# A change to a kernel

A Trainium2 kernel in raw Bass. Each change is traced through the code before it is run; then its result is given, and at the end why.

## The inputs

From the reference program:

~~~python
D_MODEL = 1024
BATCH = 1
SEQ = 256
DEPTH = 1
MIX_WIDTH = D_MODEL
POOL_WIDTH = MIX_WIDTH // 2
POOL_WINDOWS = (2, 4, 8, 16)
N_POOL_GROUPS = len(POOL_WINDOWS)
POOL_GROUP_WIDTH = POOL_WIDTH // N_POOL_GROUPS
ATTN_WIDTH = MIX_WIDTH - POOL_WIDTH
HEAD_DIM = 64
N_HEADS = ATTN_WIDTH // HEAD_DIM
IN_WIDTH = POOL_WIDTH + 3 * ATTN_WIDTH + N_HEADS
D_FF = 4 * D_MODEL
BLOCK_Q = 128
LN_EPS = 1e-5
NEG_INF = -1e30
ALPHA = float((2.0 * DEPTH) ** 0.25)
BETA = float((8.0 * DEPTH) ** -0.25)
DEPTH_2 = 2
N_MIXERS = 4
EPS = 1e-6
D_FF_2 = 2816
REL_BUCKETS = 32
REL_MAX_DIST = 2048
REL_HEADS = 8
A_HEADS = 8
A_HEAD_DIM = D_MODEL // A_HEADS
IDX_HEADS = 8
IDX_DIM = 64
TOPK_MAX = 256
Q_BLOCK = 128
A_SPLITS = (D_MODEL, 2 * D_MODEL, 3 * D_MODEL,
            3 * D_MODEL + IDX_HEADS * IDX_DIM,
            3 * D_MODEL + IDX_HEADS * IDX_DIM + IDX_DIM)
A_IN = 3 * D_MODEL + IDX_HEADS * IDX_DIM + IDX_DIM + IDX_HEADS
B_CHUNK = 128
B_HALF = 3 * D_MODEL
B_GROUPS = 8
def setup_inputs(seed=0):
    out = dict(first_inputs(seed))
    for name, value in second_inputs(seed + 1).items():
        if name != "x":
            out[name + "_2"] = value
    return out
def setup_inputs(seed=0):
    import zlib
    import numpy as np
    out = dict(_drawn_inputs(seed))
    spreads = {}
    factors = {'b_b_in_2': 3.995, 'b_ln_g_2': 3.398, 'b_ln_b_2': 8.0, 'b_b_sp_2': 3.303}
    for name, (base, spread) in spreads.items():
        noise = np.random.default_rng([zlib.crc32(name.encode()), seed]).standard_normal(out[name].shape)
        drawn = base * np.exp(spread * noise) if base else spread * noise
        out[name] = __import__('jax').numpy.asarray(drawn.astype(out[name].dtype))
    for name, factor in factors.items():
        out[name] = (out[name] * factor).astype(out[name].dtype)
    return out
~~~

## The kernel

This version passes the check below. Parts that the changes do not touch are left out, as marked.

~~~python
from collections import namedtuple
from contextlib import ExitStack
import numpy as np
import concourse.bass as bass
from concourse import mybir
F32 = mybir.dt.float32
F32R = mybir.dt.float32r
ACT = mybir.ActivationFunctionType
ALU = mybir.AluOpType
AX_X = mybir.AxisListType.X
P = 128
SEQ = 256
TT = SEQ // P
D = 1024
KD = D // P
N = 512
# ... lines 17 to 22 left out
HEADS = 8
# ... lines 24 to 32 left out
BUCKETS, MAX_DIST = 32, 2048
# ... lines 34 to 61 left out
def spread(ap, dims):
    return bass.AP(tensor=ap.tensor, offset=ap.offset, ap=[ap.ap[0]] + dims)
Fused = namedtuple("Fused", "chunks tiles rows s lead start up down gated")
Unit = namedtuple("Unit", "kind m i last to factor wait")
# ... lines 66 to 74 left out
def build(nc, dr):
    with ExitStack() as ctx:
# ... lines 77 to 90 left out
        xt = sb("xt", [P, 2, KD, SEQ], F32R)
# ... lines 92 to 96 left out
        bspb = sb("bspb", [P, 8, P])
        reg = sb("reg", [P, 7168])
        idr = sb("idr", [P, P], F32R)
        idf = sb("idf", [P, P])
        causal = sb("causal", [P, P])
        st = sb("st", [P, 264])
        acc = ctx.enter_context(nc.psum_tensor("acc", [P, 4, N], F32))
        mm = ctx.enter_context(nc.psum_tensor("mm", [P, 2, N], F32))
        tp = ctx.enter_context(nc.psum_tensor("tp", [P, 2, N], F32))
        SQ, RSTD, VAR, MV, BN, WI, PSC, BF, LRSTD = 0, 2, 4, 6, 10, 82, 106, 110, 166
        GAIN, BU = 192, 240
# ... lines 108 to 115 left out
        hi_done, lo_done, slab_used = sem("hi_done"), sem("lo_done"), sem("slab_used")
        const_loaded, half_set, idr_ready = sem("const_loaded"), sem("half_set"), sem("idr_ready")
# ... lines 118 to 127 left out
        FUSED = "unit_ready crossed evac scaled gate_ready hid_ready hi_ready ht_ready acc_ready"
        PROJ = "unit_ready evac"
# ... lines 130 to 142 left out
        at = [0]
        def slabs(n):
            at[0] += n
            return dict(first=at[0] - n, count=n)
        w_in = stage("w_in", PROJ, **slabs(9))
        gates = stage("gates", "z_ready abs_ready exp_ready ln_ready cf_ready nc_hi nc_ready cq_ready rows_ready rows_copied")
        pool = stage("pool", "d_ready d_copied y_ready hi_ready xt_ready")
        att1 = stage("att1", ATT)
        w_out = stage("w_out", "acc_ready", **slabs(4))
        l0 = stage("l0", LAYER)
        mlp = stage("mlp", "unit_ready crossed evac hid_ready hi_ready ht_ready acc_ready", **slabs(4 * (DFF1 // 512)))
# ... lines 154 to 158 left out
        a_out = stage("a_out", "acc_ready", **slabs(4))
# ... lines 160 to 165 left out
        SLABS = at[0]
# ... lines 167 to 173 left out
        def unit_list(stg, parts):
            out, m, ready = [], stg.first, 0
            for kind, dest, step, factor in parts:
                for i in range(1 if kind == "wide" else 2):
                    last = kind == "wide" or i == 1
                    ready += not last
                    out.append(Unit(
                        kind=kind, m=m, i=i, last=last, to=None if dest is None else dest + i * step,
                        factor=factor,
                        wait=(slab_used, m + (1 if kind == "wide" else 2)) if last
                        else (stg.unit_ready, ready)))
                m += 1 if kind == "wide" else 2
            assert m == stg.end
            return out
        IN_UNITS = unit_list(w_in, [("tokens", V1, N, None), ("wide", 0, 0, None), ("turned", QT1, N, DH1 ** -0.5),
                                    ("turned", KT1, N, None), ("tokens", U1, N, None)])
        A_UNITS = unit_list(a_in, [("tokens", V2, D, None), ("wide", 0, 0, None), ("turned", None, 0, None),
                                   ("turned", QT2, N, None), ("turned", QT2 + D, N, None),
                                   ("turned", KT2, N, None), ("turned", KT2 + D, N, None),
                                   ("tokens", V2 + N, D, None)])
# ... lines 194 to 199 stand in the diff
        GROUPS = [(t, hh) for t in range(TT) for hh in range(2)]
        ptf, att = hlf[:, 0, :], hlf[:, 1, :]
        nc_hi, nc_lo = ht[0:HEADS, 0, 1, 2, :], ht[0:HEADS, 0, 1, 3, :]
        def scores_of(g):
            pair = acc[:, 2 * (g % 2):2 * (g % 2) + 2, :].rearrange("p b (i n) -> p (b i) n", i=2)
            return pair[:, :, 0:P * (GROUPS[g][0] + 1)]
        forget = acc[:, :, :].rearrange("p b (i n) -> p (b i) n", i=2)
        forget_tile1 = vec[:, :, :].rearrange("p r (i n) -> p (r i) n", n=SEQ)
        def half_of(head):
            return 64 * (head % 4 // 2), (2 * (head // 4) + head % 2) * SEQ
# ... lines 210 to 217 left out
        def acc_done(eng, src, ready, last):
            if last:
                eng.wait_ge(slab_used, src.end)
            else:
                eng.wait_ge(src.acc_ready, ready)
        def unit_done(eng, stg, f, c, i):
            if i == 0:
                eng.wait_ge(stg.unit_ready, c + 1)
            else:
                eng.wait_ge(slab_used, f.up[c] + 2)
# ... lines 228 to 247 left out
        def slab_half(w, m, half):
            return w[:, m, half * D:(half + 1) * D]
# ... lines 250 to 273 left out
        def _(pq):
# ... lines 275 to 282 left out
            def power(n, value, eps, t, ready, base=0, to=LRSTD):
                pq.wait_ge(ready, base + t + 1)
                steps[0] += 1
                nc.gpsimd.tensor_scalar(st[:, VAR + t:VAR + t + 1], st[:, value:value + 1], eps, None,
                                        ALU.add).then_inc(pool_step, 1)
                pq.wait_ge(pool_step, steps[0])
                nc.gpsimd.tensor_tensor(st[:, to + t:to + t + 1], st[:, VAR + t:VAR + t + 1],
# ... lines 290 to 295 left out
            pq.dma_start(causal[:, :], dr["causal"]).then_inc(const_loaded, 16)
            for place, name in ((reg[0:BUCKETS, BUCK:BUCK + DISTS], "buckets"),
                                (reg[0:BUCKETS, REL:REL + HEADS], "rel_table"),
                                (reg[:, POOLW:POOLW + 4 * P], "pool_w"),
                                (st[:, PSC:PSC + 4], "pool_scale"),
                                (st[0:HEADS, BF:BF + 1], "b_f"),
# ... lines 302 to 305 left out
            pq.wait_ge(gates.z_ready, 1)
# ... lines 307 to 309 left out
            pq.dma_start(dr["table"], reg[0:HEADS, TABLE:TABLE + DISTS]).then_inc(table_stored, 16)
# ... lines 311 to 322 left out
            pq.dma_start(tables, bass.AP(tensor=table.tensor, offset=table.offset,
                                         ap=[[0, P], [1, HEADS * DISTS]])).then_inc(tables_stored, 16)
            b_sp = dr["b_sp"]
            pq.dma_start(bspb[:, :, :].rearrange("p g n -> p (g n)"),
# ... lines 327 to 336 left out
            pq.dma_start(htf[:, :].rearrange("p (i n) -> p i n", i=HEADS),
                         bass.AP(tensor=tables.tensor, offset=tables.offset + P - 1,
                                 ap=[[HEADS * DISTS - 1, P], [DISTS, HEADS], [1, SEQ]]))\
# ... lines 340 to 376 left out
        def _(act):
            def hi(m):
                act.wait_ge(raw_loaded[m % RAW], 16 * (m // RAW + (m % RAW == 2)))
                if m >= RING:
                    act.wait_ge(slab_used, m - RING + 1)
                nc.scalar.activation(whi[:, m % RING, :], raw[:, m % RAW, :], ACT.Copy).then_inc(hi_done, 1)
            splits = Splits(hi, SLABS)
            def tp_to_xt(ready, g, k, t, done):
                act.wait_ge(ready, g + 1)
                nc.scalar.activation(xt[:, 0, k:k + 4, t * P:(t + 1) * P], by_head(tp[:, g % 2, :]),
                                     ACT.Copy).then_inc(done, 1)
            def xt_hi(n, g):
                j, t = n.order[g]
                act.wait_ge(n.tp_ready, n.groups + g + 1)
                to, src = xt[:, 0, 4 * j:4 * j + 4, t * P:(t + 1) * P], by_head(acc[:, 2 * t + j, :])
                if n.gain is None:
                    ins = nc.scalar.activation(to, src, ACT.Copy)
                else:
                    for k in range(4):
                        at = n.gain + 4 * j + k
# ... lines 397 to 418 left out
            def rb_copy(n):
                act.wait_ge(n.row_ready, n.rows + 1)
                nc.scalar.activation(rb[:, :], acc[:, 0, 0:SEQ], ACT.Copy).then_inc(n.rb_ready, 1)
            def fused(stg, f, n, gate):
                def crossed(c, i):
# ... lines 424 to 427 left out
                    nc.scalar.activation(halves_of(unit_buf(c, i)), pair[:, :, SEQ:N], ACT.Copy)\
                      .then_inc(stg.crossed, 1)
                def hidden_hi(c, i):
                    act.wait_ge(stg.hid_ready, 2 * c + i + 1)
                    if f.gated:
                        to, src = ht[:, c % 2, 0, i, :], unit_buf(c, i)[:, 0:SEQ]
                    else:
                        to = ht[:, c % 2, 0, 2 * i:2 * i + 2, :].rearrange("p q n -> p (q n)")
                        src = unit_buf(c, i)
                    nc.scalar.activation(to, src, ACT.Copy).then_inc(stg.hi_ready, 1)
# ... lines 438 to 468 left out
            def gelu_gate(c, i):
                for b in range(2):
                    act.wait_ge(mixb.scaled, 4 * c + 2 * i + b + 1)
                    x, at = unit_buf(c, i)[:, b * SEQ:(b + 1) * SEQ], BU + 4 * c + 2 * i + b
                    ins = nc.scalar.activation(x, x, ACT.Gelu_apprx_tanh, bias=st[:, at:at + 1])
                ins.then_inc(mixb.gate_ready, 1)
            def attention(a, tiles, base, end, between=None):
# ... lines 476 to 488 left out
                def turned(g):
                    if g >= 2:
                        act.wait_ge(a.pv_ready, g)
                    for kb in range(GROUPS[g][0] + 1):
                        n = key_blocks(g) + kb
                        act.wait_ge(a.tp_ready, n + 1)
                        nc.scalar.activation(ptf[:, place_of(g) + kb * N:place_of(g) + (kb + 1) * N],
                                             tp[:, n % 2, :], ACT.Copy).then_inc(a.pt_ready, 1)
# ... lines 497 to 530 left out
            for i, ks in enumerate(PIECES):
                act.wait_ge(piece_loaded[i], 32)
                nc.scalar.activation(x_part(0, ks), x_piece(ks), ACT.Copy).then_inc(x_hi, 1)
                nc.scalar.activation(w_piece(whi, ks), w_piece(raw, ks), ACT.Copy)\
                  .then_inc(hi_done if ks[-1] % 4 == 3 else piece_hi, 1)
            act.wait_ge(raw_loaded[2], 16)
            for b in range(2):
                nc.scalar.activation(slab_half(whi, 2, b), slab_half(raw, 2, b), ACT.Copy)\
# ... lines 539 to 542 left out
            nc.scalar.activation(idr[:, :], idf[:, :], ACT.Copy).then_inc(idr_ready, 1)
            for n, u in enumerate(IN_UNITS):
                if n == GATE_UNIT + 2:
                    z, e = reg[0:HEADS, GZ:GZ + SEQ], reg[0:HEADS, GE:GE + SEQ]
                    act.wait_ge(gates.z_ready, 1)
                    nc.scalar.activation(e, z, ACT.Abs).then_inc(gates.abs_ready, 1)
                    act.wait_ge(gates.abs_ready, 1)
                    nc.scalar.activation(e, e, ACT.Exp, scale=-1.0).then_inc(gates.exp_ready, 1)
                    act.wait_ge(gates.exp_ready, 1)
                    nc.scalar.activation(e, e, ACT.Ln, bias=1.0).then_inc(gates.ln_ready, 1)
                if n == GATE_UNIT + 3:
# ... lines 554 to 562 stand in the diff
                    act.wait_ge(pool.y_ready, g // 2 + 1)
                    nc.scalar.activation(xt[:, 0, g, :], mm[:, g // 2, g % 2 * SEQ:(g % 2 + 1) * SEQ], ACT.Copy,
                                         scale=st[:, PSC + g:PSC + g + 1]).then_inc(pool.hi_ready, 1)
            attention(att1, WIDTH // P, WIDTH // P, w_in.end, pooled)
            norm(n0, squares=False)
            fused(mlp, f_mlp, None, lambda c, i: None)
            norm(n1)
            fused(ffa, f_ffa, n1, silu_gate(ffa))
            norm(n2)
            def relus(g):
# ... lines 573 to 590 left out
            for n, u in enumerate(B_UNITS):
# ... lines 592 to 594 left out
                v = reg[:, u.to:u.to + N]
# ... lines 596 to 602 left out
            for j, to, done in ((0, VAR + 1, first_sum), (1, SQ + 1, n7.sq_ready)):
                act.wait_ge(n7.sum_ready, n7.groups + j + 3)
                nc.scalar.activation(reg[:, JUNK + j * N:JUNK + (j + 1) * N], h[:, 1, j * N:(j + 1) * N], ACT.Square,
                                     scale=D ** -0.5, accum_out=st[:, to:to + 1]).then_inc(done, 1)
# ... lines 607 to 609 left out
            nc.scalar.activation(x, x, ACT.Copy, scale=st[:, RSTD + 1:RSTD + 2]).then_inc(xn_ready_act, 1)
        @block.vector
        def _(dve):
            steps = [0]
            def step(ins):
# ... lines 615 to 622 left out
            def half(t, j):
# ... lines 624 to 632 left out
            def layer_sum(src, t, j):
                acc_done(dve, src, (2 if src is w_out else 1) + t, (t, j) == (1, 1))
                step(nc.vector.scalar_tensor_tensor(half(t, j), half(t, j), ALPHA, acc[:, 2 * t + j, :],
                                                    ALU.mult, ALU.add))
                step(nc.vector.bn_stats(st[:, BN + 6 * j:BN + 6 * j + 6], half(t, j)))
# ... lines 638 to 640 left out
            def layer_rest(l, n, t, v):
# ... lines 642 to 644 left out
                for j in range(2):
                    step(nc.vector.scalar_tensor_tensor(half(t, j), half(t, j), st[:, MV + 2 * t:MV + 2 * t + 1],
                                                        vec_of(v, N, j * N), ALU.subtract, ALU.mult))
                dve.wait_ge(l.rstd_ready, t + 1)
                for j in range(2):
                    ins = nc.vector.scalar_tensor_tensor(
                        half(t, j), half(t, j), st[:, LRSTD + t:LRSTD + t + 1], vec_of(v + 1, N, j * N),
                        ALU.mult, ALU.add)
                    ins.then_inc(n.sum_ready, 1)
            def rms(n, t, v):
# ... lines 655 to 657 left out
                for j in range(2):
                    nc.vector.scalar_tensor_tensor(xn_tile(t)[:, j * N:(j + 1) * N], half(t, j),
                                                   st[:, RSTD + t:RSTD + t + 1], vec_of(v, N, j * N),
                                                   ALU.mult, ALU.mult).then_inc(xn_ready, 1)
            def add_acc(n, src, g, factor, ready, last):
                j, t = n.order[g]
                acc_done(dve, src, ready, last)
                nc.vector.scalar_tensor_tensor(half(t, j), acc[:, 2 * t + j, :],
                                               st[:, RSTD + t:RSTD + t + 1] if factor is None else factor, half(t, j),
                                               ALU.mult, ALU.add).then_inc(n.sum_ready, 1)
            def xt_lo(n, g):
                j, t = n.order[g]
                dve.wait_ge(n.hi_ready, n.groups + g + 1)
                place = slice(4 * j, 4 * j + 4), slice(t * P, (t + 1) * P)
                to, hi = xt[:, 1, place[0], place[1]], xt[:, 0, place[0], place[1]]
                src = by_head(acc[:, 2 * t + j, :])
                if n.gain is None:
                    ins = nc.vector.tensor_tensor(to, src, hi, ALU.subtract)
                else:
                    for k in range(4):
                        at = n.gain + 4 * j + k
                        ins = nc.vector.scalar_tensor_tensor(to[:, k, :], src[:, k, :], st[:, at:at + 1],
# ... lines 680 to 703 left out
            def fused(stg, f, n, unit):
                def taken(c, i):
                    dve.wait_ge(stg.crossed, 2 * c + i + 1)
                    pair = pair_of(stg, i)
                    nc.vector.tensor_tensor(halves_of(unit_buf(c, i)), pair[:, :, 0:SEQ],
                                            halves_of(unit_buf(c, i)), ALU.add).then_inc(stg.evac, 1)
# ... lines 710 to 714 left out
                def hidden_lo(c, i):
                    dve.wait_ge(stg.hi_ready, 2 * c + i + 1)
                    if f.gated:
                        x = unit_buf(c, i)[:, 0:SEQ]
                        hi, to = ht[:, c % 2, 0, i, :], ht[:, c % 2, 1, i, :]
                    else:
                        x = unit_buf(c, i)
                        hi, to = (ht[:, c % 2, part, 2 * i:2 * i + 2, :].rearrange("p q n -> p (q n)")
                                  for part in range(2))
                    nc.vector.tensor_tensor(to, x, hi, ALU.subtract).then_inc(stg.ht_ready, 1)
# ... lines 725 to 787 left out
            def normalize_v(c, t):
# ... lines 789 to 799 left out
                step(nc.vector.scalar_tensor_tensor(x, x, st[:, MV + 2 * t:MV + 2 * t + 1], gain,
                                                    ALU.subtract, ALU.mult))
                nc.vector.scalar_tensor_tensor(x, x, st[:, LRSTD + t:LRSTD + t + 1], shift, ALU.mult, ALU.add)\
                  .then_inc(vln.done, 1)
            def attention(a, width, tiles, base, end, post, between, filler):
                def maxima(g):
                    t, hh = GROUPS[g]
# ... lines 807 to 812 left out
                    step(nc.vector.tensor_reduce(mx, s, AX_X, ALU.max))
                    if a is att1:
                        cq = st[:, CQ + 8 * t + 4 * hh:CQ + 8 * t + 4 * hh + 4]
                        step(nc.vector.tensor_tensor(mx, mx, cq, ALU.add))
# ... lines 817 to 819 left out
                def scaled(g):
                    dve.wait_ge(a.pv_ready, g + 1)
                    r = RS + 4 * g
                    step(nc.vector.reciprocal(st[:, REC:REC + 4], st[:, r:r + 4]))
                    if g == 2:
                        dve.wait_ge(a.xtp_ready, tiles // 4)
                    hh = GROUPS[g][1]
                    nc.vector.tensor_tensor(by_head(att[:, hh * 4 * width:(hh + 1) * 4 * width]),
                                            by_head(mm[:, g % 2, 0:4 * width]),
                                            spread(st[:, REC:REC + 4], [[1, 4], [0, width]]), ALU.mult)\
# ... lines 830 to 834 left out
                if a is att1:
                    maxima(0)
                    maxima(1)
                    evacuate(w_in, len(IN_UNITS) - 2, IN_UNITS[-2])
# ... lines 839 to 868 left out
            def evacuate(stg, n, u):
                dve.wait_ge(*u.wait)
                if u.kind == "wide" and stg is w_in:
                    nc.vector.tensor_scalar(reg[0:HEADS, GZ:GZ + SEQ], mm[0:HEADS, n % 2, 0:SEQ],
                                            st[0:HEADS, BF:BF + 1], None, ALU.add).then_inc(gates.z_ready, 1)
                    return
                if u.kind == "wide":
                    dve.wait_ge(n2.rb_ready, n2.rows + 1)
                    nc.vector.tensor_copy(reg[64:64 + HEADS, SEL:SEL + SEQ], mm[64:64 + HEADS, n % 2, 0:SEQ])\
                      .then_inc(idx.wi_copied, 1)
                    for half in range(2):
                        ins = nc.vector.tensor_tensor(reg[64 * half:64 * half + 64, KI:KI + SEQ],
# ... lines 881 to 884 left out
                to = hid[:, u.i * N:(u.i + 1) * N] if queries else reg[:, u.to:u.to + N]
                if stg is a_in and u.kind == "tokens":
                    if n < 2:
                        dve.wait_ge(n2.rstd_ready, n2.tiles + u.i + 1)
                    ins = nc.vector.tensor_scalar(to, mm[:, n % 2, :], st[:, RSTD + u.i:RSTD + u.i + 1], None,
                                                  ALU.mult)
                elif stg is a_in:
                    ins = nc.vector.tensor_tensor(halves_of(to), halves_of(mm[:, n % 2, :]),
                                                  spread(rb[:, :], [[0, 2], [1, SEQ]]), ALU.mult)
                elif u.factor is None:
                    ins = nc.vector.tensor_copy(to, mm[:, n % 2, :])
                else:
                    ins = nc.vector.tensor_scalar(to, mm[:, n % 2, :], u.factor, None, ALU.mult)
                ins.then_inc(stg.evac, 1)
                if stg is a_in and n == GATE_UNIT + 1:
                    dve.wait_ge(idx.wi_turned, 1)
                    for t in range(TT):
                        step(nc.vector.tensor_scalar(st[:, WI + 8 * t:WI + 8 * t + 8], tp[:, 0, 8 * t:8 * t + 8],
                                                     st[:, RSTD + t:RSTD + t + 1], HEADS ** -0.5,
# ... lines 904 to 923 left out
            step(nc.vector.memset(reg[0:HEADS, ONES:ONES + SEQ], 1.0))
            for n, u in enumerate(IN_UNITS[:-2]):
                splits.upto(u.m + (3 if n < 2 else 4))
                if n == GATE_UNIT:
                    dve.wait_ge(small_loaded, 7 * 16)
                evacuate(w_in, n, u)
                if n > 0 and n != GATE_UNIT + 2:
                    splits.upto(u.m + RING - 1)
                if n == GATE_UNIT + 2:
                    z, e = reg[0:HEADS, GZ:GZ + SEQ], reg[0:HEADS, GE:GE + SEQ]
                    cf = reg[0:HEADS, CF:CF + SEQ]
                    dve.wait_ge(gates.ln_ready, 1)
                    step(nc.vector.scalar_tensor_tensor(z, z, 0.0, e, ALU.min, ALU.subtract))
                    step(nc.vector.tensor_tensor_scan(cf, reg[0:HEADS, ONES:ONES + SEQ], z, 0.0,
                                                      ALU.mult, ALU.add))
                    nc.vector.tensor_scalar(reg[0:HEADS, NCF:NCF + SEQ], cf, -1.0, None, ALU.mult)\
                      .then_inc(gates.cf_ready, 1)
                    dve.wait_ge(gates.nc_hi, 1)
                    nc.vector.tensor_tensor(nc_lo, reg[0:HEADS, NCF:NCF + SEQ], nc_hi, ALU.subtract)\
                      .then_inc(gates.nc_ready, 1)
# ... lines 944 to 960 stand in the diff
                step(nc.vector.tensor_tensor(s, s, rows[:, 4 * hh:4 * hh + 4, :], ALU.add))
            def pooled():
                evacuate(w_in, len(IN_UNITS) - 1, IN_UNITS[-1])
                for p in range(2):
                    dve.wait_ge(pool.d_ready, p + 1)
                    nc.vector.tensor_copy(htf[:, p * N:(p + 1) * N], mm[:, p, :]).then_inc(pool.d_copied, 1)
                for g in range(4):
                    dve.wait_ge(pool.hi_ready, 2 * (g // 2) + 2)
                    nc.vector.scalar_tensor_tensor(xt[:, 1, g, :], mm[:, g // 2, g % 2 * SEQ:(g % 2 + 1) * SEQ],
# ... lines 970 to 976 left out
            attention(att1, DH1, WIDTH // P, WIDTH // P, w_in.end, forget_and_mask, pooled, first_sums)
# ... lines 978 to 987 left out
            def index(g):
                t, hh = GROUPS[g]
# ... lines 990 to 992 left out
                for i in range(4):
                    rel = hlf[:, g % 2, i * keys:(i + 1) * keys]
                    w = WI + 8 * t + 4 * hh + i
                    if hh == 0 and i == 0:
                        step(nc.vector.tensor_scalar(score, rel, st[:, w:w + 1], 0.0, ALU.mult, ALU.add))
                    elif i < 3:
                        step(nc.vector.scalar_tensor_tensor(score, rel, st[:, w:w + 1], score,
                                                            ALU.mult, ALU.add))
                    else:
                        nc.vector.scalar_tensor_tensor(score, rel, st[:, w:w + 1], score, ALU.mult, ALU.add)\
                          .then_inc(idx.rel_used, 1)
                        dve.wait_ge(idx.rel_used, g + 1)
            def select(t, part):
                keys = P * (t + 1)
                score, sel = reg[:, SCORE:SCORE + keys], reg[:, SEL + t * SEQ:SEL + t * SEQ + keys]
                if part == 0:
                    diagonal = reg[:, SCORE + keys - P:SCORE + keys]
                    step(nc.vector.tensor_tensor(diagonal, diagonal, causal[:, :], ALU.add))
                for r in range(TOPK // 16):
                    step(nc.vector.max(out=st[:, TOP:TOP + 8], in_=score))
                    step(nc.vector.match_replace(out=score, in_to_replace=st[:, TOP:TOP + 8],
# ... lines 1014 to 1016 left out
                step(nc.vector.tensor_scalar(sel, score, TAKEN / 2, MASKED, ALU.is_gt, ALU.mult))
                diagonal = reg[:, SEL + t * SEQ + keys - P:SEL + t * SEQ + keys]
                step(nc.vector.tensor_tensor(diagonal, diagonal, causal[:, :], ALU.add))
            for n, u in enumerate(A_UNITS[:-2]):
# ... lines 1021 to 1023 left out
                if n > 0:
                    splits.upto(u.m + (RING - (n in (GATE_UNIT, QI_UNIT - 1)) if n < LAST_A - 3 else 2))
# ... lines 1026 to 1030 left out
            def bias_and_select(g, s):
                t, hh = GROUPS[g]
                keys = P * (t + 1)
                bias = htf[:, :].rearrange("p (i n) -> p i n", i=HEADS)[:, 4 * hh:4 * hh + 4, SEQ - keys:SEQ]
                step(nc.vector.scalar_tensor_tensor(s, s, DH2 ** -0.5, bias, ALU.mult, ALU.add))
                sel = reg[:, SEL + t * SEQ:SEL + t * SEQ + keys]
                step(nc.vector.tensor_tensor(s, s, spread(sel, [[0, 4], [1, keys]]), ALU.add))
# ... lines 1038 to 1045 left out
            def stats(n):
                u = B_UNITS[n]
                dve.wait_ge(b_in.gelu_ready, n + 1)
                at = BN + 36 * u.i + 6 * (n // 2)
                return nc.vector.bn_stats(st[:, at:at + 6], reg[:, u.to:u.to + N])
            for n, u in enumerate(B_UNITS):
# ... lines 1052 to 1055 left out
                nc.vector.scalar_tensor_tensor(reg[:, u.to:u.to + N], mm[:, n % 2, :],
                                               st[:, RSTD + u.i:RSTD + u.i + 1],
                                               vec_of(4 + n // 4, N, (n // 2 % 2) * N), ALU.mult, ALU.add)\
# ... lines 1059 to 1062 left out
            step(stats(len(B_UNITS) - 1))
# ... lines 1064 to 1075 left out
            for j in range(2):
                add_acc(n7, ffd, 2 + j, None, 2, j == 1)
                dve.wait_ge(n7.sum_ready, n7.groups + 3 + j)
                if j == 0:
                    step(nc.vector.tensor_tensor(xn_tile(1)[:, 0:N], half(1, 0), vec_of(11, N, 0), ALU.mult))
                else:
                    nc.vector.tensor_tensor(xn_tile(1)[:, N:D], half(1, 1), vec_of(11, N, N), ALU.mult)\
# ... lines 1083 to 1087 left out
        def _(pe):
# ... lines 1089 to 1098 left out
            def row(m, k, half):
                return [w[:, m % RING, k * D + half * N:k * D + (half + 1) * N] for w in (whi, wlo)]
            def wide(m, k, start, n):
                return [w[:, m % RING, k * SEQ + start:k * SEQ + start + n] for w in (whi, wlo)]
            def token_part(bank, m, t, ks, ready=None, release=False):
                for k in ks:
                    if k % 4 == 0:
                        pe.wait_ge(lo_done, m + k // 4 + 1)
                    ins = product(mm[:, bank, :], x_tile(k, t), col(m + k // 4, k % 4), k == 0, k == KD - 1)
                    if release and k % 4 == 3:
                        ins.then_inc(slab_used, 1)
                if ready is not None:
# ... lines 1111 to 1117 stand in the diff
                    elif n - 2 == GATE_UNIT:
                        pe.wait_ge(gates.z_ready, 1)
                    else:
                        pe.wait_ge(stg.evac, n - 2)
                if u.kind == "tokens":
                    token_unit(n % 2, u.m, u.i, u.last, stg.unit_ready)
                elif u.kind == "turned":
                    for j in range(2):
                        if j == 1 and middle is not None:
                            middle()
                        for k in range(KD):
                            if k % 4 == 0:
                                pe.wait_ge(lo_done, u.m + k // 4 + 1)
                            ins = product(mm[:, n % 2, j * SEQ:(j + 1) * SEQ],
                                          col(u.m + k // 4, k % 4, (2 * u.i + j) * P, P), x_all(k),
# ... lines 1133 to 1138 stand in the diff
                    for k in range(KD):
                        if stg is w_in and k == 0:
                            pe.wait_ge(piece_lo, parts + 1)
                        elif k == (4 if stg is w_in else 0):
                            pe.wait_ge(lo_done, u.m + 1)
                        ins = product(mm[:, n % 2, 0:SEQ], wide(u.m, k, 0, P), x_all(k), k == 0, k == KD - 1)
                    ins.then_inc(slab_used, 1)
            def out_part(stg, t, j, half):
                n = stg.end - stg.first
                m = stg.first + j
                pe.wait_ge(lo_done, m + 1)
                for k in range(2):
                    ins = product(acc[:, 2 * t + half, :], x_tile(2 * j + k, t), row(m, k, half),
                                  j == 0 and k == 0, j == n - 1 and k == 1)
                return ins
            def out_slab(stg, t, j):
# ... lines 1155 to 1158 left out
                for k in range(2):
                    for half in range(2):
                        ins = product(acc[:, 2 * t + half, :], x_tile(2 * j + k, t), row(m, k, half),
                                      j == 0 and k == 0, j == n - 1 and k == 1)
                        if t == 0 and j == n - 1 and k == 1:
                            ins.then_inc(stg.acc_ready, 1)
                if t == 1:
                    ins.then_inc(slab_used, 1)
            def turn_group(n, g):
                j, t = n.order[g]
                pe.wait_ge(n.sum_ready, n.groups + g + 1)
                for k in range(4):
                    ins = nc.tensor.transpose(acc[:, 2 * t + j, k * P:(k + 1) * P],
                                              h[:, t, (4 * j + k) * P:(4 * j + k + 1) * P], idf[:, :])
                ins.then_inc(n.tp_ready, 1)
            def x_ready(n, j, t):
                pe.wait_ge(n.xt_ready, n.groups + n.order.index((j, t)) + 1)
            def turn_rstd(n):
                pe.wait_ge(n.rstd_ready, n.tiles + TT)
                for t in range(TT):
                    ins = nc.tensor.transpose(acc[:, 0, t * P:(t + 1) * P],
                                              spread(st[:, RSTD + t:RSTD + t + 1], [[0, P]]), idf[:, :])
                ins.then_inc(n.row_ready, 1)
            def token_pair(n, stg, units):
# ... lines 1183 to 1185 left out
                turn_group(n, 3)
# ... lines 1187 to 1189 left out
                token_part(0, u.m, 0, range(4, KD), stg.unit_ready)
                x_ready(n, 1, 1)
                token_part(1, u.m, 1, range(4, KD), release=True)
            def fused(stg, f, norm, following=None):
# ... lines 1194 to 1198 left out
                def across(out, m, at, ks):
                    def both_parts():
                        for k in ks:
                            w = col(m + k // 4, k % 4, at, P)
                            ins = nc.tensor.matmul(halves_of(out), w[0], xt[:, :, k, :], start=k == 0,
                                                   stop=k == KD - 1)
                        return ins
                    def high_part():
                        for k in ks:
                            w = col(m + k // 4, k % 4, at, P)
# ... lines 1209 to 1216 left out
                def across_tile(out, m, at, t, ks=range(KD)):
                    tile = slice(t * P, (t + 1) * P)
                    both = halves_of(out)[:, :, tile]
                    for k in ks:
                        if k % 4 == 0:
                            pe.wait_ge(lo_done, m + k // 4 + 1)
                        w = col(m + k // 4, k % 4, at, P)
                        if k < KD - 1:
# ... lines 1225 to 1230 left out
                def up(c, i):
# ... lines 1232 to 1236 left out
                    for b in range(2):
                        for part in range(2):
                            ins = across(bank(i, b), f.up[c], at_of(i, b), range(4 * part, 4 * part + 4))
                            if i == 1 and b == 1:
                                ins.then_inc(slab_used, 1)
                    if i == 0:
                        ins.then_inc(stg.unit_ready, 1)
                def up_by_half():
# ... lines 1245 to 1247 left out
                    turn_group(norm, 3)
                    across(bank(0, 1), f.up[0], at_of(0, 1), range(4))
                    across(bank(1, 0), f.up[0], at_of(1, 0), range(4))
                    across(bank(1, 1), f.up[0], at_of(1, 1), range(4)).then_inc(slab_used, 1)
                    x_ready(norm, 1, 0)
                    x_ready(norm, 1, 1)
                    across(bank(0, 0), f.up[0], at_of(0, 0), range(4, KD))
                    across(bank(0, 1), f.up[0], at_of(0, 1), range(4, KD)).then_inc(stg.unit_ready, 1)
                    across(bank(1, 0), f.up[0], at_of(1, 0), range(4, KD))
                    across(bank(1, 1), f.up[0], at_of(1, 1), range(4, KD)).then_inc(slab_used, 1)
                def up_by_tile():
# ... lines 1259 to 1262 left out
                    turn_group(norm, 2)
                    across_tile(bank(1, 1), f.up[0], at_of(1, 1), 0)
                    turn_group(norm, 3)
# ... lines 1266 to 1272 left out
                    ins.then_inc(slab_used, 2)
                def down(c, q, t, half):
# ... lines 1275 to 1277 left out
                    return product(acc[:, 2 * t + half, :], [ht[:, c % 2, part, q, t * P:(t + 1) * P] for part in range(2)],
                                   row(m, q % 2, half), c == 0 and q == 0, c == last and q == f.tiles - 1)
                def downs(c, i):
                    for q in [i] if f.gated else [2 * i, 2 * i + 1]:
# ... lines 1282 to 1284 left out
                        if i == 1:
                            ins.then_inc(slab_used, 1)
                        if stg is mixb and q == 2 * i + (c == 0):
                            spatial(c + 1, i)
                def tail_by_half():
                    rest = [(c, q) for c in ((last - 1, last) if f.gated else (last,)) for q in range(f.tiles)]
                    for c, q in rest:
                        for t in range(TT):
                            ins = down(c, q, t, 0)
                            if (c, q) == rest[-1]:
                                ins.then_inc(stg.acc_ready, 1)
# ... lines 1296 to 1299 left out
                    ins.then_inc(stg.acc_ready, 1)
                    turn_group(following, 1)
                    for n, (c, q) in enumerate(rest):
# ... lines 1303 to 1305 left out
                        if q % 2 == 1:
                            ins.then_inc(slab_used, 1)
                def tail_by_tile():
# ... lines 1309 to 1312 left out
                    ins.then_inc(stg.acc_ready, 1)
                    for c, q in rest:
                        ins = down(c, q, 1, 0)
                    ins.then_inc(stg.acc_ready, 1)
                    for n, (c, q) in enumerate(rest):
# ... lines 1318 to 1320 left out
                        if q % 2 == 1:
                            ins.then_inc(slab_used, 1)
                def tail_at_end():
                    rest = [(c, q) for c in (last - 1, last) for q in range(f.tiles)]
                    for c, q in rest:
                        for half in range(2):
                            ins = down(c, q, 0, half)
                    ins.then_inc(stg.acc_ready, 1)
                    for c, q in rest:
                        ins = down(c, q, 1, 0)
                    ins.then_inc(stg.acc_ready, 1)
                    for c, q in rest:
                        ins = down(c, q, 1, 1)
                        if q % 2 == 1:
                            ins.then_inc(slab_used, 1)
# ... lines 1336 to 1347 left out
                by_half = following is not None and following.order is BY_HALF
# ... lines 1349 to 1359 left out
                elif following is None:
# ... lines 1361 to 1363 left out
            def attention(a, score, value, width, out, between, filler, following, v_ready):
                tiles = HEADS * width // P
                def scores(g):
                    t, hh = GROUPS[g]
                    if g >= 2:
                        pe.wait_ge(a.p_ready, g - 1)
                    for i in range(4):
                        ins = score(scores_of(g)[:, i, :], t, 4 * hh + i, P * (t + 1))
                    ins.then_inc(a.sc_ready, 1)
                def turn_probs(g):
                    t, hh = GROUPS[g]
# ... lines 1375 to 1386 left out
                def values(g):
                    t, hh = GROUPS[g]
# ... lines 1389 to 1392 left out
                    for i in range(4):
                        for kb in range(t + 1):
                            p = place_of(g) + kb * N + i * P
                            ins = nc.tensor.matmul(mm[:, g % 2, i * width:(i + 1) * width], ptf[:, p:p + P],
                                                   value(kb, 4 * hh + i), start=kb == 0, stop=kb == t)
# ... lines 1398 to 1411 left out
                if a is att1:
# ... lines 1413 to 1438 left out
                    out_part(out, 1, 2, 0)
                    out_part(out, 1, 3, 0).then_inc(out.acc_ready, 1)
                    turn_group(following, 0)
                    out_part(out, 1, 2, 1).then_inc(slab_used, 1)
                    turn_group(following, 1)
                    out_part(out, 1, 3, 1).then_inc(slab_used, 1)
# ... lines 1445 to 1454 left out
                filler(lambda: turn_att(0))
                turn_probs(2)
                pe.wait_ge(a.xt_ready, tiles // 4)
                out_slab(out, 0, 0)
                values(2)
                turn_probs(3)
                out_slab(out, 0, 1)
                values(3)
                out_slab(out, 0, 2)
# ... lines 1464 to 1481 stand in the diff
                pe.wait_ge(x_lo, i + 1)
                if ks[-1] % 4 == 3:
                    pe.wait_ge(lo_done, ks[-1] // 4 + 1)
                else:
                    parts += 1
                    pe.wait_ge(piece_lo, parts)
                for t in range(TT):
                    for k in ks:
                        ins = product(mm[:, t, :], x_tile(k, t), col(k // 4, k % 4), k == 0, k == KD - 1)
                    if t == 0 and ks[-1] == KD - 1:
# ... lines 1492 to 1508 stand in the diff
                    pe.wait_ge(w_in.evac, n - 2)
                token_part(n % 2, IN_UNITS[n].m, t, range(4 * part, 4 * part + 4),
                           w_in.unit_ready if (t, part) == (0, 1) else None, t == 1)
            pool_unit(0, 0)
            pe.wait_ge(small_loaded, 7 * 16)
            nc.tensor.matmul(tp[0:HEADS, 1, 0:DISTS], reg[0:BUCKETS, REL:REL + HEADS],
                             reg[0:BUCKETS, BUCK:BUCK + DISTS], start=True, stop=True).then_inc(table_ready, 1)
            pe.wait_ge(gates.cf_ready, 1)
            pe.wait_ge(const_loaded, 32)
            for t in range(TT):
                ins = nc.tensor.transpose(tp[:, 0, 8 * t:8 * t + 8], reg[0:HEADS, CF + t * P:CF + (t + 1) * P],
# ... lines 1520 to 1526 stand in the diff
                                        reg[r:r + 64, KT1 + c:KT1 + c + keys], start=True, stop=True)
            def pooled():
                pe.wait_ge(bands_loaded, 16)
                pe.wait_ge(w_in.evac, len(IN_UNITS) - 1)
                band = h[:, :, :].rearrange("p t d -> p (t d)")
                def banded(out, t, kind, g, first, last):
                    b = (4 * kind + g) * P
                    return nc.tensor.matmul(out, reg[:, U1 + t * N + g * P:U1 + t * N + (g + 1) * P],
                                            band[:, b:b + P], start=first, stop=last)
# ... lines 1536 to 1550 left out
            attention(att1, score1, lambda kb, head: reg[:, V1 + kb * N + head * DH1:
                                                         V1 + kb * N + (head + 1) * DH1],
                      DH1, w_out, pooled, None, n0, lambda g: None)
            pe.wait_ge(idr_ready, 1)
            fused(mlp, f_mlp, n0, n1)
            fused(ffa, f_ffa, n1, n2)
            def index_scores(g):
                t, hh = GROUPS[g]
# ... lines 1559 to 1563 left out
                for i in range(4):
                    head = 4 * hh + i
                    r, c = half_of(head)
# ... lines 1567 to 1572 left out
            for n, u in enumerate(A_UNITS[:-2]):
                if n >= 2:
                    project(a_in, n, u, (lambda: index_scores(0)) if n == QI_UNIT + 1 else None)
                if n == GATE_UNIT + 1:
                    pe.wait_ge(idx.wi_copied, 1)
                    for t in range(TT):
                        ins = nc.tensor.transpose(tp[:, 0, 8 * t:8 * t + 8],
                                                  reg[64:64 + HEADS, SEL + t * P:SEL + (t + 1) * P],
                                                  idf[64:64 + HEADS, 64:64 + HEADS])
# ... lines 1582 to 1586 left out
            def score2(out, t, head, keys):
                c = head * SEQ
                return nc.tensor.matmul(out, reg[:, QT2 + c + t * P:QT2 + c + (t + 1) * P],
                                        reg[:, KT2 + c:KT2 + c + keys], start=True, stop=True)
            def v_tile0():
                project(a_in, LAST_A - 1, A_UNITS[LAST_A - 1])
            def v_tile1(turn):
# ... lines 1594 to 1598 left out
                token_part(LAST_A % 2, u.m, u.i, range(4, KD), release=True)
            def v_ready(g):
                pe.wait_ge(a_in.evac, LAST_A + (g >= 2))
            attention(att2, score2, lambda kb, head: reg[:, V2 + kb * D + head * DH2:
                                                         V2 + kb * D + (head + 1) * DH2],
# ... lines 1604 to 1608 left out
            for n, u in enumerate(B_UNITS):
                if n >= 2:
                    project(b_in, n, u)
# ... lines 1612 to 1627 left out
def bands():
    s, to = np.arange(P)[:, None], np.arange(P)[None, :]
    out = np.zeros((P, 3, len(WINDOWS), P), np.float32)
    for g, w in enumerate(WINDOWS):
        back = to - s
        near = (back >= 0) & (back < w)
        out[:, 0, g] = near / np.minimum(to + 1, w) - (back == 0)
# ... lines 1635 to 1637 left out
def bucket_rows():
    d = np.maximum(SEQ - 1 - np.arange(DISTS), 0)
    half = BUCKETS // 2
    far = np.log(np.maximum(d, 1).astype(np.float32) / np.float32(half)) / np.float32(np.log(MAX_DIST / half))
    bucket = np.where(d < half, d, np.minimum(half + (far * np.float32(half)).astype(np.int32), BUCKETS - 1))
    return (np.arange(BUCKETS)[:, None] == bucket[None, :]).astype(np.float32)
def kernel(**inputs):
# ... lines 1645 to 1647 left out
    x, w_in, w_mix = a["x"][0], a["w_in"][0], a["a_w_in_2"][0]
    q = WIDTH
    fout = 4 * WIDTH
    gate = np.zeros((D, P), w_in.dtype)
    gate[:, :HEADS] = w_in[:, fout:fout + HEADS]
    qi, ki = 3 * D, 3 * D + HEADS * DI
    key = w_mix[:, ki:ki + DI]
    index = np.concatenate([key, w_mix[:, ki + DI:ki + DI + HEADS]], 1)
# ... lines 1656 to 1662 left out
    def paired(w, start):
        heads = start + np.arange(HEADS * 64).reshape(2, 2, 2, 64)
        return column_slabs(w, heads.transpose(0, 2, 1, 3).reshape(-1))
    slabs = np.concatenate(
        [cols(w_in, 3 * q), wide_slab(gate), paired(w_in, q), paired(w_in, 2 * q), cols(w_in, 0),
# ... lines 1668 to 1684 left out
    s, to = np.arange(P)[None, :], np.arange(P)[:, None]
# ... lines 1686 to 1712 left out
~~~

## The check

Each version is built for the chip and then run in the instruction-level simulator with its race detector on. The run must end, and the outputs must be finite and agree with the reference within bounds. A version can fail by a data race, a semaphore race, a deadlock, NaN or inf, wrong values, a read of memory that it has not written, or a refusal by the build. The simulator fills memory that was never written with NaN and refuses most reads of bytes that still belong to an earlier tile.

## Change 1, to the kernel above

~~~diff
--- before.py
+++ after.py
@@ -194,6 +194,7 @@
         B_UNITS = unit_list(b_in, [("tokens", VB + c * N, HALF_B, None) for c in range(HALF_B // N)])
         LAST_A = len(A_UNITS) - 1
         GATE_UNIT = 2
+        FIRST_PICK = 5
         QI_UNIT = 4
         INDEX_AFTER = {4: 0, 5: 1, 8: 2, 9: 3}
         SELECT_AFTER = {6: (0, 0), 7: (0, 1), 9: (1, 0), 10: (1, 1)}
@@ -554,9 +555,10 @@
                     act.wait_ge(gates.cf_ready, 1)
                     nc.scalar.activation(nc_hi, reg[0:HEADS, NCF:NCF + SEQ], ACT.Copy).then_inc(gates.nc_hi, 1)
                 if n == GATE_UNIT + 4:
-                    act.wait_ge(gates.rows_ready, 1)
-                    nc.scalar.activation(forget_tile1[:, :, 0:P], forget[:, :, 0:P], ACT.Copy)\
-                      .then_inc(gates.rows_copied, 1)
+                    for hh in range(2):
+                        act.wait_ge(gates.rows_ready, hh + 1)
+                        nc.scalar.activation(forget_tile1[:, 4 * hh:4 * hh + 4, 0:P], forget[:, 4 * hh:4 * hh + 4, 0:P],
+                                             ACT.Copy).then_inc(gates.rows_copied, 1)
                 splits.upto(u.m + RING)
             def pooled():
                 for g in range(4):
@@ -944,17 +946,20 @@
                     splits.upto(u.m + RING - 1)
                 if n == GATE_UNIT + 3:
                     dve.wait_ge(const_loaded, 32)
-                    dve.wait_ge(gates.rows_copied, 1)
-                    for to, at in ((bspb[:, :, :], 0), (forget_tile1[:, :, P:SEQ], P)):
-                        nc.vector.tensor_tensor(to, forget[:, :, at:at + P], spread(causal[:, :], [[0, HEADS], [1, P]]),
-                                                ALU.add).then_inc(gates.rows_copied, 1)
+                    for hh in range(2):
+                        dve.wait_ge(gates.rows_copied, 3 * hh + 1)
+                        heads = slice(4 * hh, 4 * hh + 4)
+                        for to, at in ((bspb[:, heads, :], 0), (forget_tile1[:, heads, P:SEQ], P)):
+                            nc.vector.tensor_tensor(to, forget[:, heads, at:at + P],
+                                                    spread(causal[:, :], [[0, 4], [1, P]]), ALU.add)\
+                              .then_inc(gates.rows_copied, 1)
                 if n == len(IN_UNITS) - 3:
                     dve.wait_ge(table_ready, 1)
                     nc.vector.tensor_copy(reg[0:HEADS, TABLE:TABLE + DISTS], tp[0:HEADS, 1, 0:DISTS])\
                       .then_inc(table_copied, 1)
                     dve.wait_ge(gates.cq_ready, 1)
                     step(nc.vector.tensor_copy(st[:, CQ:CQ + 16], tp[:, 0, 0:16]))
-            dve.wait_ge(gates.rows_copied, 3)
+            dve.wait_ge(gates.rows_copied, 6)
             def forget_and_mask(g, s):
                 t, hh = GROUPS[g]
                 rows = (bspb, forget_tile1)[t]
@@ -1111,7 +1116,7 @@
                     ins.then_inc(ready, 1)
             def token_unit(bank, m, t, last, ready):
                 token_part(bank, m, t, range(KD), None if last else ready, last)
-            def project(stg, n, u, middle=None):
+            def project(stg, n, u, middle=None, within=None):
                 if n >= 2:
                     if stg is not w_in or n - 2 < GATE_UNIT:
                         pe.wait_ge(stg.evac, n - 1)
@@ -1133,6 +1138,8 @@
                                           k == 0, k == KD - 1)
                             if u.last and j == 1 and k % 4 == 3:
                                 ins.then_inc(slab_used, 1)
+                            if within is not None:
+                                within(KD * j + k)
                     if not u.last:
                         ins.then_inc(stg.unit_ready, 1)
                 else:
@@ -1464,18 +1471,17 @@
                 turn_att(1)
                 out_slab(out, 0, 3)
                 pe.wait_ge(a.xt_ready, tiles // 4 + 1)
-                for half in range(2):
-                    for j in range(2):
-                        ins = out_part(out, 1, j, half)
-                        if half == 1:
-                            ins.then_inc(slab_used, 1)
+                out_part(out, 1, 0, 0)
+                out_part(out, 1, 1, 0)
                 pe.wait_ge(a.xt_ready, tiles // 2)
+                out_part(out, 1, 2, 0)
                 turn_group(following, 0)
+                out_part(out, 1, 3, 0).then_inc(out.acc_ready, 1)
                 turn_group(following, 1)
-                out_part(out, 1, 2, 0)
-                out_part(out, 1, 3, 0).then_inc(out.acc_ready, 1)
+                out_part(out, 1, 0, 1).then_inc(slab_used, 1)
+                out_part(out, 1, 1, 1).then_inc(slab_used, 1)
+                turn_group(following, 2)
                 out_part(out, 1, 2, 1).then_inc(slab_used, 1)
-                turn_group(following, 2)
                 out_part(out, 1, 3, 1).then_inc(slab_used, 1)
             parts = 0
             for i, ks in enumerate(PIECES):
@@ -1492,17 +1498,21 @@
                         ins.then_inc(w_in.unit_ready, 1)
                 if ks[-1] % 4 == 3:
                     ins.then_inc(slab_used, 1)
+            def forget_row(step):
+                head = step - FIRST_PICK
+                if not 0 <= head < HEADS:
+                    return
+                if head == 0:
+                    pe.wait_ge(gates.nc_ready, 1)
+                    pe.wait_ge(idr_ready, 1)
+                pick = spread(idr[0:HEADS, head:head + 1], [[0, P]])
+                nc.tensor.matmul(forget[:, head, :], pick, nc_hi, start=True, stop=False)
+                ins = nc.tensor.matmul(forget[:, head, :], pick, nc_lo, start=False, stop=True)
+                if head % 4 == 3:
+                    ins.then_inc(gates.rows_ready, 1)
             for n, u in enumerate(IN_UNITS[:-2]):
                 if n >= 2:
-                    project(w_in, n, u)
-                if n == GATE_UNIT + 3:
-                    pe.wait_ge(gates.nc_ready, 1)
-                    pe.wait_ge(idr_ready, 1)
-                    for head in range(HEADS):
-                        pick = spread(idr[0:HEADS, head:head + 1], [[0, P]])
-                        nc.tensor.matmul(forget[:, head, :], pick, nc_hi, start=True, stop=False)
-                        ins = nc.tensor.matmul(forget[:, head, :], pick, nc_lo, start=False, stop=True)
-                    ins.then_inc(gates.rows_ready, 1)
+                    project(w_in, n, u, within=forget_row if n == GATE_UNIT + 4 else None)
             def pool_unit(t, part):
                 n = len(IN_UNITS) - 2 + t
                 if part == 0:
@@ -1520,7 +1530,7 @@
                                           idf[0:HEADS, 0:HEADS])
             ins.then_inc(gates.cq_ready, 1)
             pe.wait_ge(w_in.evac, len(IN_UNITS) - 3)
-            pe.wait_ge(gates.rows_copied, 3)
+            pe.wait_ge(gates.rows_copied, 6)
             def score1(out, t, head, keys):
                 r, c = half_of(head)
                 return nc.tensor.matmul(out, reg[r:r + 64, QT1 + c + t * P:QT1 + c + (t + 1) * P],
~~~

### Trace

1. The hunks in order.
 - Constant: `FIRST_PICK = 5` is added.
 - ACT, n = 6: one copy of `forget` columns 0:P into `forget_tile1` becomes two copies of four heads. `rows_ready` is awaited at 1 and 2, and `rows_copied` is incremented twice.
 - DVE, n = 5: two adds become four, behind waits `rows_copied` 1 and 4. The closing wait goes from 3 to 6.
 - PE `project`: a `within` callback in the "turned" branch.
 - PE attention tail: the `out_part` and `turn_group` calls for tile 1 are reordered, touching acc banks 0 to 3, `slab_used` and `acc_ready`.
 - PE main loop: the forget matmuls move from after unit 5 into unit 6, with `rows_ready` incremented twice.
 - PE: the wait before the scores goes from 3 to 6.

2. Unit numbering. `IN_UNITS` gives n = 0, 1 tokens (m = 0), n = 2 wide (m = 2), n = 3, 4 for QT1 (m = 3), n = 5, 6 for KT1 (m = 5), n = 7, 8 for U1 (m = 7). `GATE_UNIT + 4` is 6, which lies in `IN_UNITS[:-2]` and is "turned", so the callback does run. Calls carry `KD * j + k` = 0..15. Steps 0 to 4 return, step 5 is head 0, step 8 (j = 1, k = 0) is head 3, step 12 is head 7, and steps 13 to 15 return. All eight heads are written, and `head % 4 == 3` gives `rows_ready` 1 and 2.

3. Does the callback disturb the projection? Unit 6 accumulates in mm bank 0, while `forget[:, head, :]` lies in acc bank head // 2. The Trainium skill's PSUM page says a first matmul clears the written bits of its own 2 KiB bank only, so mm's open group keeps its bits. Heads 0 and 1 share acc bank 0, but head 0's pair is complete before head 1 starts, and clearing bits leaves data. `forget_row` has its own `ins`, so the `slab_used` increments on steps 11 and 15 stay on the projection's products. Closed.

4. Operands. `pick`, `nc_hi` and `nc_lo` are the same as before, with `nc_ready` and `idr_ready` waited at head 0. Slices `4 * hh:4 * hh + 4` of `forget` and `forget_tile1` are [P, 4, 128]; `bspb[:, heads, :]` is [P, 4, 128]; `spread(causal[:, :], [[0, 4], [1, P]])` matches. Each DVE add has one PSUM input and one SBUF input. Legal.

5. Can PE stall inside unit 6 in a cycle? At step 5 it needs `nc_ready`, which DVE issues at its n = 4 after ACT's `nc_hi` at ACT's n = 5. DVE's n = 4 needs unit 4, done earlier on PE. ACT's n = 5 needs `cf_ready` from DVE, and before it only splits up to slab 2 + RING, whose `slab_used` 3 comes from unit 2. No dependence on unit 6.
 DVE at n = 5 now waits for head 3, which is inside unit 6. Unit 6 needs `evac` 4 (units 0, 1, 3, 4, all evacuated before DVE's n = 5) and `lo_done` 6 and 7. Unit 5 reads the same slabs 5 and 6 and had to finish before `evacuate(w_in, 5, ...)` returned, so both low halves exist. ACT at n = 6 has passed its n = 5 splits, which need at most `slab_used` 5, from unit 4. Neither blocked engine owes PE anything for steps 5 to 12. No cycle.

6. `rows_copied` is incremented by two engines. Could DVE's wait at 4 be met by the wrong increments? Before DVE's second pass the increments possible are ACT hh = 0, ACT hh = 1 and DVE's two from hh = 0: four in all, so 4 requires every one. For the wait at 1, DVE has issued none, and ACT's second follows its first in a FIFO queue, so 1 is ACT's first. ACT's second may land before or after DVE's two, but no wait uses 2 or 3. The final 6 requires all six. Closed.

7. PSUM banks during the overlap. After `rows_ready` 1, ACT reads banks 0 and 1 while PE writes heads 4 to 7 in banks 2 and 3. DVE hh = 0 reads banks 0 and 1 only after ACT's copy completed. ACT hh = 1 then reads banks 2 and 3, after `rows_ready` 2, possibly beside DVE on 0 and 1. DVE hh = 1 follows ACT hh = 1 through the wait at 4. No two engines share a bank. PE's scores overwrite acc only after `rows_copied` 6. The destinations are disjoint too: ACT writes columns 0:P of `forget_tile1`, DVE P:SEQ.

8. Attention tail. The att1 branch prints its own ending, so this one serves att2, with tiles = 8 * 128 / 128 = 8. `xt_ready` waits are at 3 and 4. `out_part(out, 1, 0, 0)` and `(1, 1, 0)` read `x_tile` 0 to 3 of tile 1 after 3; the j = 2, 3 parts read tiles 4 to 7 after 4. Each bank still sees j = 0, 1, 2, 3: bank 2 gets 0, 1, 2, 3 with start at j = 0 and stop at j = 3, and bank 3 likewise.

9. Do the transposes overwrite open sums? The order of `following` is not printed. The removed text had `turn_group(following, 1)` before bank 2 or 3 was finished, so group 1 must be in tile 0: banks 0 and 1 for groups 0 and 1. It also had group 2 before `(1, 3, 1)`, so group 2 is (0, 1), bank 2. In the new order group 0 goes while bank 2 is open and group 1 after bank 2 is complete; neither touches banks 2 or 3. Group 2 comes after `acc_ready` reached 3, so DVE can read bank 2 and raise `sum_ready`, while bank 3 is still accumulating. Safe.

10. Does ACT's `xt_hi` overwrite `xt` too soon? Group 2's copy writes `xt[:, 0, 0:4, P:2P]`, which the j = 0, 1 parts of tile 1 read. Their last readers, `(1, 0, 1)` and `(1, 1, 1)`, now run later but still before `turn_group(following, 2)`. The skill's PSUM page says matmuls complete in program order, so `tp_ready` follows them. The remaining `(1, 2, 1)` and `(1, 3, 1)` read rows 4 to 7, belonging to group 3, which is turned later. Groups 0 and 1 write tile 0's columns, finished with `out_slab(out, 0, 3)`. Closed.

11. Slab release. The first two a_out slabs are now released after the waits for `xt_ready` 4 and for `sum_ready` of groups 0 and 1. If DVE or ACT had to split a slab reusing those slots before raising those semaphores, PE would wait forever. `add_acc` itself needs only `acc_ready` 1 and 2, raised in `out_slab(out, 0, 3)`. The splits between, in the attention helpers, are left out, so this remains a possibility that no printed line shows. `slab_used` still rises in order j = 0, 1, 2, 3, four in all, and `acc_ready` still three.

12. Weighing. No certain fault appears. The riskiest new access is DVE's read of forget banks 2 and 3, closed by `dve.wait_ge(gates.rows_copied, 3 * hh + 1)` at 4, which needs all four earlier increments. The residual risk is a deadlock through the later slab release in step 11. The forecast is that the version passes.

Verdict before the run: it passes the check (chance of passing: 84 in 100).

### Result

The version passed the check.

## Why change 1 passed

A near version failed with a data race:

~~~text
RaceCondition: Single-core race (core 0)
WRITE(xt) without proper synchronization with prior op READ(xt) which is PE instruction #3349, but this WRITE is only synchronized with PE instructions through #3347.
Prior Instruction I-8861 :  PE Matmult out=[dt.float32@acc_set+1536:[[2048, 128], [1, 512]]] in=[dt.float32r@wlo_set+8704:[[12288, 128], [1, 512]], dt.float32r@xt_set+640:[[4096, 128], [1, 128]]] start_tensor_calc=False stop_tensor_calc=False tile_size=(128, 128) tile_position=(0, 0) 
[cut]
~~~

From that version to this one:

~~~diff
--- before.py
+++ after.py
@@ -195,5 +195,5 @@
         LAST_A = len(A_UNITS) - 1
         GATE_UNIT = 2
-        FIRST_PICK = 4
+        FIRST_PICK = 5
         QI_UNIT = 4
         INDEX_AFTER = {4: 0, 5: 1, 8: 2, 9: 3}
@@ -1480,6 +1480,6 @@
                 turn_group(following, 1)
                 out_part(out, 1, 0, 1).then_inc(slab_used, 1)
+                out_part(out, 1, 1, 1).then_inc(slab_used, 1)
                 turn_group(following, 2)
-                out_part(out, 1, 1, 1).then_inc(slab_used, 1)
                 out_part(out, 1, 2, 1).then_inc(slab_used, 1)
                 out_part(out, 1, 3, 1).then_inc(slab_used, 1)
~~~

The easiest place to break was the reordered tail. ACT's `xt_hi` waits on `n.tp_ready`, which only the last transpose of `turn_group` raises, and then overwrites `xt[:, 0, 4 * j:4 * j + 4, ...]`. The attention output being multiplied by `out_part` sits in the same bytes. Here `out_part(out, 1, 1, 1).then_inc(slab_used, 1)` precedes `turn_group(following, 2)`, so group 2's `tp_ready` comes after the last reads of tile 1, rows 0 to 3. The PSUM page's rule that matmuls complete in program order makes that one wait sufficient.

The near version swapped these two lines. It also had `FIRST_PICK = 4`, which only starts the forget rows one step earlier and touches no byte of `xt`. Its message shows the matmul left unprotected: output `acc_set+1536` is bank 3 (3 × 512), and `xt_set+640` is part 0, row 2, tile 1 (2 × 256 + 128). That is the j = 1, half 1 call's read. The write was ordered only through PE #3347, while the read is #3349. The writer is likely group 2's `xt_hi`; the message names only `WRITE(xt)`. `out_part(out, 1, 2, 1)` and `out_part(out, 1, 3, 1)` may still follow the transposes, since they read rows 4 to 7.

The forget rows hold separately: `rows_ready` 1 and 2 gate ACT, and `rows_copied` 1, 4 and 6 gate DVE and the scores.

On a chip. No chip run of this version is shown, and a pass in the simulator leaves that open.

The trace in hindsight. The forecast was right. Step 10 decided it: it placed the last readers of rows 0 to 3, `(1, 0, 1)` and `(1, 1, 1)`, before `turn_group(following, 2)`, and the near version's message confirms that this order is needed for `(1, 1, 1)`. Recounted: callback steps 5 to 12 give heads 0 to 7; `evac` 4 comes from units 0, 1, 3, 4; four increments precede the wait at 4. Step 9 inferred the unprinted order of `following` from the removed code, and step 8 assumed that the att1 branch ends on its own, partly in left-out lines. Step 11 left open a deadlock through later slab release, resting on unprinted splits; the completed run settles that for the simulator.

To carry over. When matmuls are reordered around a transpose whose semaphore lets another engine overwrite their operand buffer, check that every read of the overwritten rows and columns is issued before that transpose.
